# A change to a kernel

A Trainium2 kernel in raw Bass. Each change is traced through the code before it is run; then its result is given, and at the end why.

## The inputs

From the reference program:

~~~python
D_MODEL = 1024
BATCH = 1
SEQ = 256
DEPTH = 2
MLA_HEADS = 8
MLA_NOPE = 64
MLA_ROPE = 32
MLA_QK = MLA_NOPE + MLA_ROPE
MLA_V = 64
Q_LORA = 384
KV_LORA = 256
ROPE_THETA = 10000.0
Q_BLOCK = 128
MLA_WIDTH = MLA_HEADS * MLA_V
HG_HEADS = 4
HG_DK = 128
HG_DV = 128
HG_CHUNK = 32
HG_KW = HG_HEADS * HG_DK
HG_WIDTH = HG_HEADS * HG_DV
D_FF = -(-8 * D_MODEL // (3 * 256)) * 256
NORM_EPS = 1e-6
IN_SPLITS = (Q_LORA, KV_LORA, MLA_ROPE, HG_KW, HG_KW, HG_WIDTH, HG_WIDTH, D_MODEL, D_MODEL)
D_IN = sum(IN_SPLITS)
HEAD_DIM = 64
N_ATTN_HEADS = 8
N_KV_HEADS = 2
GQA_GROUP = N_ATTN_HEADS // N_KV_HEADS
ATTN_WIDTH = N_ATTN_HEADS * HEAD_DIM
KV_WIDTH = N_KV_HEADS * HEAD_DIM
ROPE_DIM = HEAD_DIM // 4
ROPE_THETA_2 = 500000.0
DILATED_PATTERNS = ((128, 1), (512, 4), (2048, 16))
ATTN_BLOCK = 128
SSM_HEAD_DIM = 64
SSM_HEADS = 16
SSM_INNER = SSM_HEADS * SSM_HEAD_DIM
SSM_GROUPS = 2
D_STATE = 128
CONV_WIDTH = 4
CHUNK = 128
CONV_CH = SSM_INNER + 2 * SSM_GROUPS * D_STATE
def setup_inputs(seed=0):
    out = dict(first_inputs(seed))
    for name, value in second_inputs(seed + 1).items():
        if name != "x":
            out[name + "_2"] = value
    return out
def setup_inputs(seed=0):
    import zlib
    import numpy as np
    out = dict(_drawn_inputs(seed))
    spreads = {}
    factors = {'mla_norm_cq': 8.0,
     'mla_norm_ckv': 8.0,
     'mla_q_norm': 8.0,
     'mla_k_norm': 8.0,
     'hg_out_norm': 3.833,
     'conv_b_2': 5.426,
     'ssm_norm_2': 14.013,
     'norm_ffn_2': 3.865,
     'final_norm_2': 8.146}
    for name, (base, spread) in spreads.items():
        noise = np.random.default_rng([zlib.crc32(name.encode()), seed]).standard_normal(out[name].shape)
        drawn = base * np.exp(spread * noise) if base else spread * noise
        out[name] = __import__('jax').numpy.asarray(drawn.astype(out[name].dtype))
    for name, factor in factors.items():
        out[name] = (out[name] * factor).astype(out[name].dtype)
    return out
~~~

## The kernel

This version passes the check below. Parts that the changes do not touch are left out, as marked.

~~~python
import math
from contextlib import ExitStack
import numpy as np
import concourse.bass as bass
from concourse import mybir
F32 = mybir.dt.float32
F32R = mybir.dt.float32r
I32 = mybir.dt.int32
U8 = mybir.dt.uint8
ALU = mybir.AluOpType
ACT = mybir.ActivationFunctionType
AX = mybir.AxisListType
P = 128
T = 256
NT = T // P
D = 1024
KD = D // P
DEPTH = 2
FF = 2816
FW = 256
FSTEPS = FF // FW
RING = 6
SLOT = 1024
QL, KVL, RA = 384, 256, 32
HA, NOPE, DQK, DV = 8, 64, 96, 64
# ... lines 26 to 28 left out
HB, HKV, DB = 8, 2, 64
RB = 16
SH, SP, SI, SN = 16, 64, 1024, 128
# ... lines 32 to 34 left out
XD = XBC + SH
# ... lines 36 to 45 left out
        self.k, self.layer = 0, None
    def begin(self, layer):
        self.layer = layer
    def mark(self, name=None):
        self.k += 1
        if name is not None:
            self.table[self.layer, name] = self.k
        return self.sem, 1
# ... lines 54 to 59 left out
    def at(self, layer, name):
        return self.sem, (self.old[layer, name] if self.old else 1)
    def now(self, layer):
        return self.sem, self.k
class Chunk:
    def __init__(self, name, weight, rows, col, ncols, nk, ktiles, stat, tile0, wide=False):
        self.name, self.weight, self.rows, self.col, self.ncols = name, weight, rows, col, ncols
        self.ktiles, self.stat, self.tile0, self.wide = ktiles, stat, tile0, wide
        self.slots = [(k, min(nk, ktiles - k)) for k in range(0, ktiles, nk)]
def plan_a():
    ch = {}
    def add(*args, **kw):
        ch[args[0]] = Chunk(*args, **kw)
# ... lines 73 to 112 left out
def plan_b():
    ch = {}
    def add(*args, **kw):
        ch[args[0]] = Chunk(*args, **kw)
    for i in range(3):
        add(f"qkv{i}", "w_in_2", D, 256 * i, 256, 4, KD, "h", 0)
    for i in range(4):
        add(f"xd{i}", "w_in_2", D, 1792 + 388 * i, 388, 2, KD, "h", 0)
    for i in range(2):
# ... lines 122 to 135 stand in the diff
    return ch, plan
class Order:
    def __init__(self, chunks, plan):
        self.chunks, self.plan = chunks, plan
        self.slot_no, self.turn, self.before, self.pair, self.pair_turn = {}, {}, {}, {}, {}
# ... lines 141 to 156 left out
        self.slots = self.ffn0 + 6 * FSTEPS
# ... lines 158 to 171 left out
CH_A, PLAN_A = plan_a()
CH_B, PLAN_B = plan_b()
ORD = (Order(CH_A, PLAN_A), Order(CH_B, PLAN_B))
READ_A = {"hq": ("act", "hq.t1"), "hf": ("act", "hf.t1"), "hi": ("act", "hi.t1"), "hg": ("act", "hg.t1")}
READ_A.update({f"{n}{i}": ("act", f"{n}{i}.t1") for n in ("mla", "uq", "ukv") for i in range(2)})
READ_A.update({f"gate{i}": ("act", f"gate{i}.t1") for i in range(4)})
READ_A.update({f"{n}{i}": ("dve", f"{n}{i}.t1") for n in ("pa", "pb", "wo") for i in range(2)})
READ_B = {f"qkv{i}": ("act", f"qkv{i}.t1") for i in range(3)}
# ... lines 180 to 190 stand in the diff
     "hgT0": ("h", 4, 2, 0.5), "hgT1": ("h", 6, 2, 0.5),
     **{f"yT{i}": ("h", 2 * i, 2, 0.5) for i in range(4)}},
    {"attT0": ("st", 0, 2, 1.0), "attT1": ("st", 2, 2, 1.0),
     **{f"ssT{i}": ("h", 2 * i, 2, 1.0) for i in range(4)}},
)
# ... lines 196 to 203 stand in the diff
BASE, SLOTS = {}, []
for _layer in LAYERS:
    BASE[_layer] = len(SLOTS)
    SLOTS += [(_layer, _s) for _s in range(ORD[_layer[0]].slots)]
# ... lines 208 to 213 left out
def build(nc, A, out, table):
    ctx = ExitStack()
    with ctx:
        def sb(name, shape, dt=F32):
            return ctx.enter_context(nc.sbuf_tensor(name, shape, dt))
        def sem(name):
            return ctx.enter_context(nc.semaphore(name))
# ... lines 221 to 227 left out
        w_lo = sb("w_lo", [P, RING, SLOT], F32R)
# ... lines 229 to 239 left out
        ssm = sb("ssm", [P, 352])
        rows = sb("rows", [P, P])
        conv = sb("conv", [P, 60])
        arena = sb("arena", [P, 26112])
        acc = [ctx.enter_context(nc.psum_tensor(f"acc{i}", [P, 512], F32)) for i in range(4)]
        misc = [ctx.enter_context(nc.psum_tensor(f"misc{i}", [P, 512], F32)) for i in range(4)]
        ident = const[:, C_ID:C_ID + P]
        tri = const[:, C_TRI:C_TRI + P]
        stat = {"h": (h_hi, h_lo), "st": (st_hi, st_lo)}
        def carve(at, *shape):
            v = arena[:, at:at + int(np.prod(shape))]
            names = "abcd"[:len(shape)]
            if len(shape) == 1:
                return v
            return v.rearrange(f"p ({' '.join(names)}) -> p {' '.join(names)}",
                               **{c: s for c, s in zip(names[1:], shape[1:])})
# ... lines 256 to 260 left out
        X = carve(4096, 2, 1024)
# ... lines 262 to 267 left out
        AT = carve(22528, HG, 3, P)
        sq = carve(14336, 2, 16, DQK)
        hdump = carve(14336, NT, HG, DK)
        zqkv = carve(4096, NT, 768)
        xd = carve(5632, NT, XD)
# ... lines 273 to 279 stand in the diff
        ys = carve(2048, NT, SI)
        qkT = (carve(14336, 16, T), carve(10784, HB + HKV, T))
        va = (carve(13312, NT, HA, DV), zqkv[:, :, 640:768].rearrange("p t (h d) -> p t h d", h=HKV))
        Sx = (carve(24064, 2, 512), carve(22852, 2, 512))
        PTx = (carve(25088, 2, 512), carve(23876, 2, 512))
        att = (carve(6144, NT, 512), carve(21828, NT, 512))
        oh = carve(7168, NT, 512)
        rope = (carve(24064, 4, 16, 16), carve(24900, 4, NT * 10, 8))
# ... lines 288 to 294 stand in the diff
        posf = ssm[:, 336:338]
        posi = sb("posi", [P, NT], I32)
        PE, AC, DV_, PO = (Progress(nc, ctx, n, table) for n in
# ... lines 298 to 301 left out
        landed = [sem(f"weights_landed{r}") for r in range(RING)]
# ... lines 303 to 308 left out
        def par_at(layer):
            block, l = layer
            return par_in, l * PARS[block] + (DEPTH * PARS[0] if block else 0) + PARS[block]
# ... lines 312 to 319 left out
        def bc(ap, shape):
            return ap.to_broadcast(shape)
# ... lines 322 to 408 left out
        def _(pe):
            def product(dst, st, k, t, rhs_hi, rhs_lo, first, last):
                hi, lo = st
                cols = slice(t * P, (t + 1) * P)
# ... lines 413 to 419 left out
            def run_slot(layer, name, i):
# ... lines 421 to 423 left out
                k0, nk = c.slots[i]
# ... lines 425 to 438 left out
                for kk in range(nk):
                    k = k0 + kk
                    if name == "qkv0" and k == 2:
                        shared(layer, "nT2")
                        shared(layer, "nT3")
                    if name == "qkv0" and k % 2 == 0:
                        pe.wait_ge(*DV_.at(layer, f"nT{k // 2}"))
                    if c.stat == "mix":
                        st, tile = (stat["st"], k) if k < 4 else (stat["h"], k - 4)
                    else:
                        st, tile = stat[c.stat], c.tile0 + k
                    for t in range(NT):
                        for half in range(2 if c.wide else 1):
                            n = 512 if c.wide else c.ncols
# ... lines 453 to 459 stand in the diff
                o = ORD[block]
                u = o.turn[name]
                if u >= 4:
# ... lines 463 to 468 left out
            def transposes(layer, name, blocks, n=P):
# ... lines 470 to 472 left out
                tr.then_inc(*PE.mark(name))
            def scores(layer, g):
# ... lines 475 to 479 left out
                for i, hd in enumerate(heads):
                    mm = pe.matmul(b[:, i * keys:(i + 1) * keys], qk[0:d, hd, nq * P:(nq + 1) * P],
                                   qk[0:d, HB + hd // group, 0:keys], start=True, stop=True)
                mm.then_inc(*PE.mark(f"S{g}"))
            def weigh(layer, g):
# ... lines 485 to 489 left out
                heads, nk = (range(4 * g, 4 * g + 4), 1) if g < 2 else (range(2 * g - 4, 2 * g - 2), 2)
                for i, hd in enumerate(heads):
                    for k in range(nk):
                        at = (i * nk + k) * P
                        mm = pe.matmul(b[:, i * 64:(i + 1) * 64], pt[:, at:at + P],
# ... lines 495 to 531 left out
            def shared_a(layer, name, kind, i):
# ... lines 533 to 560 left out
                elif name == "GX":
                    pe.wait_ge(*DV_.at(layer, "X8"))
                    b = bank_of(layer, name)
                    for hd in range(HG):
                        mm = pe.matmul(b[:, hd * P:(hd + 1) * P], X[:, 0, hd * T:hd * T + P],
                                       X[:, 0, hd * T + P:hd * T + T], start=True, stop=True)
                    mm.then_inc(*PE.mark(name))
                elif kind == "oH":
# ... lines 569 to 572 left out
                    for hd in range(HG):
                        cols = slice(hd * P, (hd + 1) * P)
                        if i == 0:
                            mm = pe.matmul(b[:, cols], AT[:, hd, 0, :], vh[:, 0, cols], start=True, stop=True)
                        else:
                            pe.matmul(b[:, cols], AT[:, hd, 2, :], vh[:, 0, cols], start=True, stop=False)
                            mm = pe.matmul(b[:, cols], AT[:, hd, 1, :], vh[:, 1, cols], start=False, stop=True)
                    mm.then_inc(*PE.mark(name))
# ... lines 581 to 591 left out
            def shared_b(layer, name, kind, i):
                if kind == "cvT":
                    pe.wait_ge(*par_at(layer))
                    b = bank_of(layer, name)
                    pe.transpose(b[:, 0:P], rows[:, :], ident).then_inc(*PE.mark(name))
                elif kind == "qkT":
                    if i == 0:
                        pe.wait_ge(*DV_.at(layer, "qk"))
# ... lines 600 to 607 stand in the diff
                    pe.wait_ge(*AC.at(layer, f"conv_silu{i % 2}"))
                    t, half = i // 2, i % 2
                    transposes(layer, name, [cv[:, 4 * half + k, t * P:(t + 1) * P] for k in range(4)])
                elif kind == "cb":
# ... lines 612 to 614 left out
                    pe.matmul(b[:, T:T + P], cv[:, 8 + i, P:T], cv[:, 10 + i, P:T], start=True, stop=True)\
                        .then_inc(*PE.mark(name))
                elif name == "cs":
# ... lines 618 to 621 left out
                    pe.matmul(b[:, 32:48], bc(tri[:, P - 1:P], [P, P]), dt_a[:, 0:16], start=True, stop=True)\
                        .then_inc(*PE.mark(name))
                elif kind == "cr":
                    b = bank_of(layer, name)
                    for n, (hd, t) in enumerate((hd, t) for hd in (2 * i, 2 * i + 1) for t in range(NT)):
                        a = dt_a[:, 16 * t + hd:16 * t + hd + 1]
                        mm = pe.matmul(b[:, n * P:(n + 1) * P], bc(a, [P, P]), tri, start=True, stop=True)
# ... lines 629 to 643 stand in the diff
                    transposes(layer, name, [ys[:, t, k * P:(k + 1) * P] for k in (2 * i, 2 * i + 1)
                                             for t in range(NT)])
                else:
                    raise ValueError(name)
            def feed_forward(layer):
                o = ORD[layer[0]]
                base = BASE[layer] + o.ffn0
                def gate_up(g, i, behind, between=None):
                    pe.wait_ge(*DV_.at(layer, behind))
                    banks = acc[0:2] if i == 0 else misc[2:4]
                    for q in range(4):
# ... lines 655 to 662 left out
                        for kk in range(2):
                            for t in range(NT):
                                at = kk * 512
                                mm = product(banks[t][:, :], stat["h"], 2 * q + kk, t,
# ... lines 667 to 669 left out
                        mm.then_inc(*PE.slot("used", g + q))
                def turn(i):
# ... lines 672 to 677 left out
                def half_down(g, i, half, tiles=range(NT)):
                    for t in tiles:
                        at = half * 512
                        mm = product(acc[2 * half + t][:, :], stat["st"], (g - base) % 2 + (2 if i == 10 else 0), t,
# ... lines 682 to 736 left out
        def _(act):
            split = [0]
            def split_until(layer, n):
                n = min(BASE[layer] + n, TOTAL)
                for g in range(split[0], n):
                    act.wait_ge(*landed_at(g))
                    if g >= RING:
                        act.wait_ge(*PE.of("used", g - RING))
                    w = words(g)
                    act.activation(w_hi[:, g % RING, 0:w], w_raw[:, g % RING, 0:w], ACT.Copy)\
                        .then_inc(*AC.slot("hi", g))
                split[0] = max(split[0], n)
            def wait_bank(layer, name):
                split_until(layer, ORD[layer[0]].before["misc", name] + LOOK)
                act.wait_ge(*PE.at(layer, name))
                return misc[ORD[layer[0]].turn[name] % 4]
# ... lines 753 to 759 left out
            def operand(layer, name):
                where, tile, n, scale = OPERANDS[layer[0]][name]
                b = wait_bank(layer, name)
                dst = stat[where][0][:, tile:tile + n, :].rearrange("p k t -> p (k t)")
                act.activation(dst, b[:, 0:n * T], ACT.Copy, scale=scale).then_inc(*AC.mark(f"hi.{name}"))
# ... lines 765 to 784 left out
            def softmax(layer, g, scale):
                block = layer[0]
                split_until(layer, ORD[block].before["misc", f"S{g}"] + LOOK)
                act.wait_ge(*DV_.at(layer, f"S{g}"))
                n, keys = (4, P) if g < 2 else (2, T)
                for i in range(n):
                    v = Sx[block][:, g % 2, i * keys:(i + 1) * keys]
                    c = (g % 4) * 4 + i
                    e = act.activation(v, v, ACT.Exp, scale=scale, bias=small[:, 144 + c:145 + c],
                                       accum_out=small[:, 160 + c:161 + c])
                    e.then_inc(*AC.mark(f"p{g}"))
            def turned_weights(layer, g):
                b = wait_bank(layer, f"PT{g}")
                if g >= 2:
                    act.wait_ge(*PE.at(layer, f"O{g - 2}"))
                act.activation(PTx[layer[0]][:, g % 2, :], b[:, :], ACT.Copy).then_inc(*AC.mark(f"PT{g}"))
# ... lines 801 to 828 left out
            def copy_product(layer, name, dst, func=ACT.Copy, rms=None):
                banks = wait_product(layer, name)
                n = ORD[layer[0]].chunks[name].ncols
                for t in range(NT):
                    scale = 1.0 if rms is None else inv(layer, rms, t)
                    act.activation(dst(t), banks[t][:, 0:n], func, scale=scale).then_inc(*AC.mark(f"{name}.t{t}"))
# ... lines 835 to 927 left out
            def body_b(layer):
                sc = float(DB) ** -0.5
                act.wait_ge(*par_at(layer))
# ... lines 931 to 934 left out
                act.wait_ge(*PO.at(layer, "r.nT"))
                for i in range(3):
                    copy_product(layer, f"qkv{i}", lambda t: zqkv[:, t, 256 * i:256 * i + 256], rms="x")
                for i in range(5):
                    b = wait_bank(layer, f"qkT{i}")
                    act.activation(qkT[1][0:DB, 2 * i:2 * i + 2, :].rearrange("p h t -> p (h t)"), b[0:DB, :],
                                   ACT.Copy).then_inc(*AC.mark(f"qkT{i}"))
                def mixed(i):
                    copy_product(layer, f"xd{i}", lambda t: xd[:, t, 388 * i:388 * i + 388], rms="x")
# ... lines 944 to 993 stand in the diff
                        c = M_HG + 2 * g + t
# ... lines 995 to 1024 stand in the diff
                feed_forward(layer)
            act.wait_ge(shifted, 1)
            act.activation(lbw[:, 0:8], lbw[:, 0:8], ACT.Exp).then_inc(lb_exp, 1)
# ... lines 1028 to 1040 left out
        def _(dve):
            split = [0]
            def split_until(layer, n):
                n = min(BASE[layer] + n, TOTAL)
                for g in range(split[0], n):
                    dve.wait_ge(*AC.of("hi", g))
                    w = words(g)
                    dve.tensor_tensor(w_lo[:, g % RING, 0:w], w_raw[:, g % RING, 0:w],
                                      w_hi[:, g % RING, 0:w].bitcast(F32), ALU.subtract)\
                        .then_inc(*DV_.slot("lo", g))
                split[0] = max(split[0], n)
            def wait_bank(layer, name):
                split_until(layer, ORD[layer[0]].before["misc", name] + LOOK)
                dve.wait_ge(*PE.at(layer, name))
                return misc[ORD[layer[0]].turn[name] % 4]
# ... lines 1056 to 1062 left out
            def operand(layer, name):
                where, tile, n, scale = OPERANDS[layer[0]][name]
                split_until(layer, ORD[layer[0]].before["misc", name] + LOOK)
                dve.wait_ge(*AC.at(layer, f"hi.{name}"))
                b = misc[ORD[layer[0]].turn[name] % 4]
                hi, lo = (s[:, tile:tile + n, :].rearrange("p k t -> p (k t)") for s in stat[where])
                dve.scalar_tensor_tensor(out=lo, in0=b[:, 0:n * T], scalar=scale, in1=hi.bitcast(F32),
                                         op0=ALU.mult, op1=ALU.subtract).then_inc(*DV_.mark(name))
# ... lines 1071 to 1097 left out
            def weighed(layer, g):
                block = layer[0]
                n, c = (4 if g < 2 else 2), (g % 4) * 4
                dve.wait_ge(*AC.at(layer, f"p{g}"))
                dve.reciprocal(small[:, 176 + c:176 + c + n], small[:, 160 + c:160 + c + n]).then_inc(*DV_.mark())
                b = wait_bank(layer, f"O{g}")
                dve.wait_ge(*DV_.now(layer))
                t, h0 = (0, 4 * g) if g < 2 else (1, 2 * g - 4)
                dst = att[block][:, t, h0 * 64:(h0 + n) * 64].rearrange("p (h d) -> p h d", h=n)
                r = small[:, 176 + c:176 + c + n].rearrange("p (h a) -> p h a", a=1)
                dve.tensor_tensor(dst, b[:, 0:n * 64].rearrange("p (h d) -> p h d", h=n), bc(r, [P, n, 64]), ALU.mult)\
                    .then_inc(*DV_.mark(f"O{g}"))
# ... lines 1110 to 1169 left out
            def body_a(layer):
# ... lines 1171 to 1287 left out
                for i in range(2):
                    banks = wait_product(layer, f"wo{i}")
# ... lines 1290 to 1293 left out
            def body_b(layer):
                sc = float(DB) ** -0.5
                dve.wait_ge(*par_at(layer))
                for i in range(1, 4):
                    norm_operand(layer, f"nT{i}")
                dve.memset(xc[:, :, 0:TAPS - 1], 0.0).then_inc(*DV_.mark("pad"))
                b = wait_bank(layer, "cvT0")
                dve.tensor_copy(conv[:, 0:48], b[:, 0:48]).then_inc(*DV_.mark("cvT0"))
                b = wait_bank(layer, "cvT1")
                dve.tensor_copy(conv[:, 48:60], b[:, 48:60]).then_inc(*DV_.mark("cvT1"))
                split_until(layer, ORD[1].chunk_end("qkv2") + LOOK)
                dve.wait_ge(*AC.at(layer, "qkv2.t1"))
                qk = zqkv[:, :, 0:640].rearrange("p t (h d) -> p t h d", h=10)
                cos, sin = (bc(v.rearrange("p (t a d) -> p t a d", t=NT, a=1), [P, NT, 10, 8]) for v in (cosb, sinb))
                dve.wait_ge(trig, 2)
                rotate(layer, qk[:, :, :, 0:8], qk[:, :, :, 8:16], cos, sin,
                       [rope[1][:, i, :, :].rearrange("p (t h) d -> p t h d", t=NT) for i in range(4)], "qk")
# ... lines 1311 to 1321 stand in the diff
                                                     in1=cv[:, k, :], op0=ALU.mult, op1=ALU.add)\
# ... lines 1323 to 1400 stand in the diff
                    dve.wait_ge(*PO.at(layer, f"r.s{g}"))
                    for t in range(NT):
                        c = RS + M_HG + 2 * g + t
                        v = ys[:, t, 512 * g:512 * g + 512]
# ... lines 1405 to 1433 stand in the diff
                for i in range(4):
                    norm_operand(layer, f"mT{i}")
                feed_forward(layer)
# ... lines 1437 to 1453 left out
            dve.tensor_tensor(lbw[:, 4:8], lbw[:, 4:8], lbw[:, 8:12], ALU.subtract).then_inc(shifted, 1)
# ... lines 1455 to 1497 left out
        def _(pool):
# ... lines 1499 to 1514 left out
            def body_a(layer):
                pool.wait_ge(*AC.at(layer, "ms.nT"))
                inverse_rms(layer, M_X, 2, None, 0)
                pool.wait_ge(*PO.now(layer))
                pool.tensor_tensor(small[:, RS + M_H:RS + M_H + 2], small[:, RS + M_X:RS + M_X + 2],
                                   halves[:, 0:2], ALU.mult).then_inc(*PO.mark("r.nT"))
                pool.wait_ge(*AC.at(layer, "ms.c"))
                inverse_rms(layer, M_CQ, 4, "r.c", 0)
                pool.wait_ge(*par_at(layer))
                for t in range(NT):
# ... lines 1525 to 1527 left out
                    pool.tensor_tensor(v, v, bc(g, [P, HG, DK]), ALU.mult).then_inc(*PO.mark("sgg"))
# ... lines 1529 to 1537 left out
                    inverse_rms(layer, c, 4, f"r.h{t}", 0)
                pool.wait_ge(*AC.at(layer, "ms.mT"))
                inverse_rms(layer, M_Y, 2, "r.mT", 0)
# ... lines 1541 to 1554 stand in the diff
                inverse_rms(layer, M_Y, 2, "r.mT", 1)
            pool.wait_ge(exponent, 1)
# ... lines 1557 to 1560 left out
            for t in range(NT):
                r = small[:, RS + t:RS + t + 1]
                pool.wait_ge(fin_ms, t + 1)
                pool.tensor_tensor(r, small[:, t:t + 1], epsilons[:, 16:17], ALU.add).then_inc(fin_r, 1)
# ... lines 1565 to 1573 left out
    for tile, at, keys in ((0, 0, P), (1, P, T)):
# ... lines 1575 to 1599 left out
def program(nc, arrays, table):
    A = {name: nc.dram_tensor(f"in_{name}", a.shape, mybir.dt.from_np(a.dtype), kind="ExternalInput").ap()
# ... lines 1602 to 1622 left out
~~~

## The check

Each version is built for the chip and then run in the instruction-level simulator with its race detector on. The run must end, and the outputs must be finite and agree with the reference within bounds. A version can fail by a data race, a semaphore race, a deadlock, NaN or inf, wrong values, a read of memory that it has not written, or a refusal by the build. The simulator fills memory that was never written with NaN and refuses most reads of bytes that still belong to an earlier tile.

## Change 1, to the kernel above

~~~diff
--- before.py
+++ after.py
@@ -122,14 +122,15 @@
         add(f"z{i}", "w_in_2", D, 768 + 512 * i, 512, 2, KD, "h", 0)
     for i in range(2):
         add(f"wo{i}", "w_out_2", 1536, 512 * i, 512, 2, 12, "mix", 0)
+        ch[f"wo{i}"].slots = [(k, 2) for k in (0, 2, 8, 10, 4, 6)]
     def whole(n):
         return [("slot", n, i) for i in range(len(ch[n].slots))]
     order = """
-        nT0 nT1 qkv0 nT2 nT3 qkv0 qkv1 qkv1 cvT0 cvT1 qkv2 qkv2 xd0 xd0 qkT0 qkT1 qkT2 qkT3 qkT4 xd0 S0 S1 xd0
-        xd1 PT0 S2 xd1 xT0 O0 PT1 S3 xd1 O1 PT2 S4 xd1 xd2 O2 PT3 S5 xd2 xT1 O3 PT4 xd2 xT2 O4 PT5 xd2 O5
-        xd3 attT0 attT1 xd3 xT3 xd3 xd3 z0 xT4 xT5 z0 z0 xsT0 xsT1 xsT2 xsT3 z0 z1 cb0 cb1 cs cr0 cr1
-        z1 y0 cr2 z1 y1 cr3 z1 y2 cr4 wo0 y3 cr5 wo0 y4 cr6 wo1 y5 cr7 ssT0 ssT1 wo1 y6 y7 wo0 wo0 wo1
-        ssT2 ssT3 wo1 wo0 wo0 wo1 mT0 mT1 wo1 mT2 mT3"""
+        nT0 nT1 qkv0 nT2 nT3 qkv0 qkv1 qkv1 cvT0 cvT1 qkv2 qkv2 xd3 xd3 qkT0 qkT1 qkT2 qkT3 qkT4 xd3 S0 S1 xd3
+        xd2 PT0 S2 xd2 xT5 O0 PT1 S3 xd2 O1 PT2 S4 xd2 xd1 O2 PT3 S5 xd1 xT4 O3 PT4 cs xd1 O4 PT5 xd1 O5
+        xd0 attT0 attT1 cr4 xd0 xT3 cr5 xT2 xd0 cr6 xd0 cb0 cb1 z1 xT1 xT0 z1 xsT1 xsT3 z1 z1 y4 cr7
+        z0 y5 cr0 xsT0 xsT2 z0 y6 cr1 z0 y7 cr2 z0 wo0 y0 cr3 wo0 y1 ssT2 ssT3 wo1 y2 wo1 y3
+        wo0 wo0 wo1 ssT0 ssT1 wo1 wo0 wo0 wo1 mT0 mT1 wo1 mT2 mT3"""
     slots = {n: whole(n) for n in ch}
     plan = [slots[n].pop(0) if n in ch else ("misc", n) for n in order.split()]
     assert not any(slots.values())
@@ -180,11 +181,12 @@
 READ_B.update({f"xd{i}": ("act", f"xd{i}.t1") for i in range(4)})
 READ_B.update({f"z{i}": ("act", f"z{i}.t1") for i in range(2)})
 READ_B.update({f"wo{i}": ("dve", f"wo{i}.t1") for i in range(2)})
-ACT_READS = ("hqT", "hfT", "qkT", "PT", "GX", "xT", "cr")
+ACT_READS = ("hqT", "hfT", "qkT", "PT", "GX", "xT", "xsT", "cr")
+PAIRS = (4, 5, 6, 7, 0, 1, 2, 3)
 def reader(block, name):
     if block == 0 and name.startswith("oH"):
         return "dve", name
-    return ("act" if name.startswith(ACT_READS) else "dve"), name
+    return ("act", f"xs{name[3:]}") if name.startswith("xsT") else ("act" if name.startswith(ACT_READS) else "dve", name)
 OPERANDS = (
     {"cT0": ("st", 0, 2, 1.0), "cT1": ("st", 2, 2, 1.0), "cT2": ("st", 4, 1, 1.0),
      "attT0": ("st", 0, 2, 1.0), "attT1": ("st", 2, 2, 1.0),
@@ -196,8 +198,8 @@
 NEEDS = (
     {**{("mla0", i): f"nT{i}" for i in range(4)}, ("uq0", 0): "cT1", ("ukv0", 0): "cT2", ("pa0", 0): "attT1",
      ("pb0", 0): "hgT1", **{("wo0", i): f"yT{i}" for i in range(4)}},
-    {("wo0", 0): "attT1", ("wo0", 2): "ssT1",
-     ("wo0", 4): "ssT3"},
+    {("wo0", 0): "attT1", ("wo0", 2): "ssT3",
+     ("wo0", 4): "ssT1"},
 )
 LOOK = RING - 1
 LAYERS = [(block, l) for block in range(2) for l in range(DEPTH)]
@@ -273,7 +275,6 @@
         xs = carve(5632, NT, SI)
         zs = carve(8736, NT, SI)
         xc = carve(13344, 12, T + TAPS - 1)
-        xdt = carve(13344, NT, SI)
         cv = carve(16452, 12, T)
         cbm = carve(19524, 2, 384)
         Ex = (carve(20292, 2, 384), carve(21060, 2, 384), carve(22852, 2, 384))
@@ -288,7 +289,7 @@
         prm = ssm[:, 0:48]
         dt_u, dt_m, dt_v, dt_a = (ssm[:, 48 + 32 * i:80 + 32 * i] for i in range(4))
         ea = ssm[:, 176:192]
-        cs = ssm[:, 192:240]
+        shift = ssm[:, 192:224]
         ncx = ssm[:, 240:256]
         cosb, sinb, angs = ssm[:, 256:272], ssm[:, 272:288], ssm[:, 288:304]
         turns_, wrap = ssm[:, 304:320], ssm[:, 320:336]
@@ -453,7 +454,8 @@
                             at = kk * c.ncols + half * 512
                             bank = 2 * (half if c.wide else o.pair[name]) + t
                             mm = product(acc[bank][:, 0:n], st, tile, t, w_hi[:, g % RING, at:at + n],
-                                         w_lo[:, g % RING, at:at + n], k == 0, k == c.ktiles - 1)
+                                         w_lo[:, g % RING, at:at + n], i == 0 and kk == 0,
+                                         i == len(c.slots) - 1 and kk == nk - 1)
                 mm.then_inc(*PE.slot("used", g))
             def bank_of(layer, name):
                 block = layer[0]
@@ -600,8 +602,7 @@
                     transposes(layer, name, [zqkv[:, t, hd * DB:hd * DB + DQK] for hd in (2 * i, 2 * i + 1)
                                              for t in range(NT)], DQK)
                 elif kind == "xT":
-                    if i != 2:
-                        pe.wait_ge(*AC.at(layer, f"xd{(0, 1, 1, 2, 3, 3)[i]}.t1"))
+                    pe.wait_ge(*AC.at(layer, f"xd{(0, 0, 1, 1, 2, 3)[i]}.t1"))
                     transposes(layer, name, [xd[:, t, k * P:(k + 1) * P] for k in (2 * i, 2 * i + 1)
                                              for t in range(NT)])
                 elif kind == "xsT":
@@ -629,15 +630,17 @@
                     mm.then_inc(*PE.mark(name))
                 elif kind == "y":
                     pe.wait_ge(*DV_.at(layer, f"M{i}"))
+                    if i in (0, 4):
+                        pe.wait_ge(*AC.at(layer, f"xs{2 + i // 4}"))
                     b = bank_of(layer, name)
                     for u in range(2):
                         hd = 2 * i + u
-                        E = Ex[i % 3][:, u, :]
+                        E = Ex[PAIRS.index(i) % 3][:, u, :]
                         cols = slice(hd * SP, (hd + 1) * SP)
-                        pe.matmul(b[:, u * SP:(u + 1) * SP], E[:, 0:P], xdt[:, 0, cols], start=True, stop=True)
+                        pe.matmul(b[:, u * SP:(u + 1) * SP], E[:, 0:P], xs[:, 0, cols], start=True, stop=True)
                         at = P + u * SP
-                        pe.matmul(b[:, at:at + SP], E[:, P:2 * P], xdt[:, 0, cols], start=True, stop=False)
-                        mm = pe.matmul(b[:, at:at + SP], E[:, 2 * P:3 * P], xdt[:, 1, cols], start=False, stop=True)
+                        pe.matmul(b[:, at:at + SP], E[:, P:2 * P], xs[:, 0, cols], start=True, stop=False)
+                        mm = pe.matmul(b[:, at:at + SP], E[:, 2 * P:3 * P], xs[:, 1, cols], start=False, stop=True)
                     mm.then_inc(*PE.mark(name))
                 elif kind == "ssT":
                     pe.wait_ge(*DV_.at(layer, f"ys{i // 2}"))
@@ -944,50 +947,22 @@
                 def channels(i):
                     b = wait_bank(layer, f"xT{i}")
                     act.activation(xc[:, 2 * i:2 * i + 2, TAPS - 1:], b[:, :].rearrange("p (k t) -> p k t", k=2),
-                                   ACT.Copy).then_inc(*AC.mark(f"xT{i}"))
+                                   ACT.Copy).then_inc(*AC.mark())
+                    if i == 5:
+                        act.wait_ge(*DV_.at(layer, "cvT1"))
+                    for k in (2 * i, 2 * i + 1):
+                        act.activation(cv[:, k, :], b[:, (k % 2) * T:(k % 2 + 1) * T], ACT.Identity,
+                                       scale=conv[:, 36 + k:37 + k], bias=conv[:, 48 + k:49 + k])\
+                            .then_inc(*AC.mark(f"xT{i}"))
                 def conv_silu(g):
-                    act.wait_ge(*DV_.at(layer, f"conv{2 * g + 1}"))
+                    act.wait_ge(*DV_.at(layer, f"conv{2 * g}"))
                     act.activation(cv[:, 4 * g:4 * g + 4, :], cv[:, 4 * g:4 * g + 4, :], ACT.Silu)\
                         .then_inc(*AC.mark(f"conv_silu{g}"))
-                softmax(layer, 0, sc)
-                softmax(layer, 1, sc)
-                mixed(0)
-                act.wait_ge(*DV_.at(layer, "pad"))
-                turned_weights(layer, 0)
-                softmax(layer, 2, sc)
-                channels(0)
-                turned_weights(layer, 1)
-                softmax(layer, 3, sc)
-                turned_weights(layer, 2)
-                softmax(layer, 4, sc)
-                mixed(1)
-                turned_weights(layer, 3)
-                softmax(layer, 5, sc)
-                channels(1)
-                turned_weights(layer, 4)
-                channels(2)
-                turned_weights(layer, 5)
-                mixed(2)
-                operand(layer, "attT0")
-                operand(layer, "attT1")
-                channels(3)
-                mixed(3)
-                channels(4)
-                channels(5)
-                act.wait_ge(*DV_.at(layer, "dt_u"))
-                act.activation(dt_v, dt_v, ACT.Exp).then_inc(*AC.mark())
-                act.activation(ea, prm[:, 16:32], ACT.Exp).then_inc(*AC.mark())
-                act.wait_ge(*AC.now(layer))
-                act.activation(dt_v, dt_v, ACT.Ln, bias=1.0).then_inc(*AC.mark("dt_ln"))
-                conv_silu(0)
-                conv_silu(1)
-                for i in range(4):
+                def turned_states(i):
                     t, half = i // 2, i % 2
                     b = wait_bank(layer, f"xsT{i}")
                     act.activation(xs[:, t, 512 * half:512 * half + 512], b[:, :], ACT.Copy)\
                         .then_inc(*AC.mark(f"xs{i}"))
-                conv_silu(2)
-                copy_product(layer, "z0", lambda t: zs[:, t, 0:512], ACT.Silu, "x")
                 def group_squares(g):
                     act.wait_ge(*DV_.at(layer, f"ysz{g}"))
                     for t in range(NT):
@@ -995,30 +970,80 @@
                         act.activation(zs[:, t, 512 * g:512 * g + 512], ys[:, t, 512 * g:512 * g + 512], ACT.Square,
                                        scale=(SI // 2) ** -0.5,
                                        accum_out=small[:, c:c + 1]).then_inc(*AC.mark(f"ms.s{g}"))
-                for hp in range(SH // 2):
-                    if hp == 4:
-                        copy_product(layer, "z1", lambda t: zs[:, t, 512:1024], rms="x")
+                def decays(hp):
+                    j = PAIRS.index(hp)
                     b = wait_bank(layer, f"cr{hp}")
-                    act.wait_ge(*DV_.at(layer, f"cr{hp}"))
-                    E = Ex[hp % 3]
+                    if j == 0:
+                        act.wait_ge(*DV_.at(layer, "cs"))
+                    if j >= 3:
+                        act.wait_ge(*PE.at(layer, f"y{PAIRS[j - 3]}"))
+                    E = Ex[j % 3]
                     for u in range(2):
-                        act.activation(E[:, u, P:2 * P], b[:, (2 * u + 1) * P:(2 * u + 2) * P], ACT.Exp,
-                                       bias=ncx[:, 2 * hp + u:2 * hp + u + 1]).then_inc(*AC.mark(f"cr{hp}"))
-                    both = E.rearrange("p u (b t) -> p u b t", b=3)
-                    for c in (0, 2):
-                        act.activation(both[:, :, c, :], both[:, :, c, :], ACT.Exp).then_inc(*AC.mark(f"ex{hp}"))
-                    if hp == 5:
-                        split_until(layer, ORD[1].before["misc", "cr6"] + LOOK)
-                        group_squares(0)
+                        hd = 2 * hp + u
+                        for part, src, bias in ((0, 2 * u, shift[:, hd:hd + 1]), (1, 2 * u + 1, ncx[:, hd:hd + 1]),
+                                                (2, 2 * u + 1, shift[:, 16 + hd:17 + hd])):
+                            act.activation(E[:, u, part * P:(part + 1) * P], b[:, src * P:(src + 1) * P], ACT.Exp,
+                                           bias=bias).then_inc(*AC.mark(f"cr{hp}"))
+                softmax(layer, 0, sc)
+                softmax(layer, 1, sc)
+                mixed(3)
+                act.wait_ge(*DV_.at(layer, "pad"))
+                turned_weights(layer, 0)
+                softmax(layer, 2, sc)
+                channels(5)
+                turned_weights(layer, 1)
+                softmax(layer, 3, sc)
+                turned_weights(layer, 2)
+                softmax(layer, 4, sc)
+                mixed(2)
+                turned_weights(layer, 3)
+                softmax(layer, 5, sc)
+                act.wait_ge(*DV_.at(layer, "dt_u"))
+                act.activation(dt_v, dt_v, ACT.Exp).then_inc(*AC.mark())
+                act.activation(ea, prm[:, 16:32], ACT.Exp).then_inc(*AC.mark())
+                act.wait_ge(*AC.now(layer))
+                act.activation(dt_v, dt_v, ACT.Ln, bias=1.0).then_inc(*AC.mark("dt_ln"))
+                channels(4)
+                act.wait_ge(*DV_.at(layer, "dt"))
+                act.activation(dt_v, dt_m, ACT.Ln).then_inc(*AC.mark("log_dt"))
+                turned_weights(layer, 4)
+                turned_weights(layer, 5)
+                mixed(1)
+                operand(layer, "attT0")
+                operand(layer, "attT1")
+                decays(4)
+                channels(3)
+                decays(5)
+                channels(2)
+                decays(6)
+                mixed(0)
+                conv_silu(2)
+                channels(1)
+                channels(0)
+                conv_silu(1)
+                turned_states(1)
+                turned_states(3)
+                conv_silu(0)
+                copy_product(layer, "z1", lambda t: zs[:, t, 512:1024], ACT.Silu, "x")
+                decays(7)
+                decays(0)
+                turned_states(0)
+                turned_states(2)
+                decays(1)
+                split_until(layer, ORD[1].before["misc", "cr2"] + LOOK)
+                group_squares(1)
+                decays(2)
+                copy_product(layer, "z0", lambda t: zs[:, t, 0:512], rms="x")
+                decays(3)
+                operand(layer, "ssT2")
+                operand(layer, "ssT3")
+                split_until(layer, ORD[1].before["misc", "y3"] + LOOK)
+                act.wait_ge(*AC.at(layer, "z0.t1"))
+                for t in range(NT):
+                    act.activation(zs[:, t, 0:512], zs[:, t, 0:512], ACT.Silu).then_inc(*AC.mark("z0_silu"))
+                group_squares(0)
                 operand(layer, "ssT0")
                 operand(layer, "ssT1")
-                split_until(layer, ORD[1].before["misc", f"y{SH // 2 - 1}"] + LOOK)
-                act.wait_ge(*AC.at(layer, "z1.t1"))
-                for t in range(NT):
-                    act.activation(zs[:, t, 512:1024], zs[:, t, 512:1024], ACT.Silu).then_inc(*AC.mark("z1_silu"))
-                group_squares(1)
-                operand(layer, "ssT2")
-                operand(layer, "ssT3")
                 for i in range(4):
                     norm_operand(layer, f"mT{i}")
                 squares(layer, "mT")
@@ -1311,11 +1336,9 @@
                 def convolve(i):
                     split_until(layer, ORD[1].before["misc", f"xT{i}"] + LOOK)
                     dve.wait_ge(*AC.at(layer, f"xT{i}"))
-                    for k in (2 * i, 2 * i + 1):
-                        dve.tensor_scalar(cv[:, k, :], xc[:, k, 3:3 + T], conv[:, 36 + k:37 + k],
-                                          conv[:, 48 + k:49 + k], ALU.mult, ALU.add).then_inc(*DV_.mark())
                     for tap in range(3):
-                        dve.wait_ge(*DV_.now(layer))
+                        if tap:
+                            dve.wait_ge(*DV_.now(layer))
                         for k in (2 * i, 2 * i + 1):
                             dve.scalar_tensor_tensor(out=cv[:, k, :], in0=xc[:, k, tap:tap + T],
                                                      scalar=conv[:, 12 * tap + k:12 * tap + k + 1],
@@ -1323,78 +1346,68 @@
                                 .then_inc(*DV_.mark(f"conv{i}"))
                 row_max(layer, 0, sc)
                 row_max(layer, 1, sc)
-                row_max(layer, 2, sc)
-                weighed(layer, 0)
-                row_max(layer, 3, sc)
-                convolve(0)
-                weighed(layer, 1)
-                row_max(layer, 4, sc)
-                weighed(layer, 2)
-                row_max(layer, 5, sc)
-                weighed(layer, 3)
-                convolve(1)
-                weighed(layer, 4)
-                weighed(layer, 5)
-                operand(layer, "attT0")
-                operand(layer, "attT1")
-                convolve(2)
-                convolve(3)
                 split_until(layer, ORD[1].chunk_end("xd3") + LOOK)
                 dve.wait_ge(*AC.at(layer, "xd3.t1"))
                 v3 = [v.rearrange("p (t h) -> p t h", t=NT) for v in (dt_u, dt_m, dt_v, dt_a)]
                 one_row = prm[:, 0:16].rearrange("p (a h) -> p a h", a=1)
                 dve.tensor_tensor(v3[0], xd[:, :, XBC:XD], bc(one_row, [P, NT, 16]), ALU.add).then_inc(*DV_.mark())
                 dve.wait_ge(*DV_.now(layer))
-                dve.tensor_scalar(dt_m, dt_u, 0.0, None, ALU.max).then_inc(*DV_.mark())
                 dve.tensor_scalar(dt_a, dt_u, -1.0, None, ALU.mult).then_inc(*DV_.mark())
                 dve.wait_ge(*DV_.now(layer))
                 dve.tensor_tensor(dt_v, dt_u, dt_a, ALU.min).then_inc(*DV_.mark("dt_u"))
-                convolve(4)
+                row_max(layer, 2, sc)
+                weighed(layer, 0)
+                row_max(layer, 3, sc)
+                convolve(5)
+                weighed(layer, 1)
+                row_max(layer, 4, sc)
+                weighed(layer, 2)
+                row_max(layer, 5, sc)
+                weighed(layer, 3)
                 dve.wait_ge(*AC.at(layer, "dt_ln"))
-                dve.tensor_tensor(dt_m, dt_m, dt_v, ALU.add).then_inc(*DV_.mark("dt"))
+                dve.scalar_tensor_tensor(out=dt_m, in0=dt_u, scalar=1e-37, in1=dt_v, op0=ALU.max, op1=ALU.add)\
+                    .then_inc(*DV_.mark("dt"))
                 dve.wait_ge(*DV_.now(layer))
                 ea3 = bc(ea.rearrange("p (a h) -> p a h", a=1), [P, NT, 16])
                 dve.scalar_tensor_tensor(out=v3[3], in0=v3[1], scalar=-1.0, in1=ea3, op0=ALU.mult, op1=ALU.mult)\
                     .then_inc(*DV_.mark("dt_a"))
-                convolve(5)
-                for i in range(4):
-                    t, half = i // 2, i % 2
-                    split_until(layer, ORD[1].before["misc", f"xsT{i}"] + LOOK)
-                    dve.wait_ge(*AC.at(layer, f"xs{i}"))
-                    b = misc[ORD[1].turn[f"xsT{i}"] % 4]
-                    r = dt_m[:, 16 * t + 8 * half:16 * t + 8 * half + 8].rearrange("p (h a) -> p h a", a=1)
-                    dve.tensor_tensor(xdt[:, t, 512 * half:512 * half + 512].rearrange("p (h d) -> p h d", h=8),
-                                      b[:, :].rearrange("p (h d) -> p h d", h=8), bc(r, [P, 8, SP]), ALU.mult)\
-                        .then_inc(*DV_.mark(f"xsT{i}"))
+                convolve(4)
+                weighed(layer, 4)
+                b = wait_bank(layer, "cs")
+                dve.wait_ge(*AC.at(layer, "log_dt"))
+                dve.tensor_tensor(shift, dt_v, b[:, 0:32], ALU.subtract).then_inc(*DV_.mark())
+                dve.wait_ge(*DV_.now(layer))
+                dve.tensor_tensor(ncx, shift[:, 0:16], b[:, 32:48], ALU.add).then_inc(*DV_.mark("cs"))
+                weighed(layer, 5)
+                operand(layer, "attT0")
+                operand(layer, "attT1")
+                convolve(3)
+                convolve(2)
                 for g in range(2):
                     b = wait_bank(layer, f"cb{g}")
                     dve.tensor_tensor(cbm[:, g, 0:P], b[:, 0:P], tri, ALU.mult).then_inc(*DV_.mark())
                     dve.tensor_copy(cbm[:, g, P:2 * P], b[:, P:2 * P]).then_inc(*DV_.mark())
                     dve.tensor_tensor(cbm[:, g, 2 * P:3 * P], b[:, 2 * P:3 * P], tri, ALU.mult)\
                         .then_inc(*DV_.mark(f"cb{g}"))
-                b = wait_bank(layer, "cs")
-                dve.tensor_copy(cs, b[:, 0:48]).then_inc(*DV_.mark("cs"))
-                dve.wait_ge(*DV_.now(layer))
-                dve.tensor_tensor(ncx, cs[:, 32:48], cs[:, 0:16], ALU.subtract).then_inc(*DV_.mark())
                 def head_pair_out(hp):
                     b = wait_bank(layer, f"y{hp}")
-                    cols = slice(2 * hp * SP, (2 * hp + 2) * SP)
-                    dve.tensor_tensor(ys[:, :, cols], b[:, 0:T].rearrange("p (t c) -> p t c", t=NT), xs[:, :, cols],
-                                      ALU.add).then_inc(*DV_.mark(f"y{hp}"))
-                def exponents(hp):
-                    b = wait_bank(layer, f"cr{hp}")
-                    if hp >= 3:
-                        dve.wait_ge(*PE.at(layer, f"y{hp - 3}"))
                     for u in range(2):
                         hd = 2 * hp + u
-                        for t in range(NT):
-                            dve.tensor_scalar(Ex[hp % 3][:, u, 2 * t * P:(2 * t + 1) * P],
-                                              b[:, (2 * u + t) * P:(2 * u + t + 1) * P],
-                                              cs[:, 16 * t + hd:16 * t + hd + 1], 0.0, ALU.subtract, ALU.min)\
-                                .then_inc(*DV_.mark(f"cr{hp}"))
+                        cols = slice(hd * SP, (hd + 1) * SP)
+                        src = b[:, 0:T].rearrange("p (t c) -> p t c", t=NT)[:, :, u * SP:(u + 1) * SP]
+                        dve.scalar_tensor_tensor(out=ys[:, :, cols], in0=xs[:, :, cols],
+                                                 scalar=prm[:, 32 + hd:33 + hd], in1=src, op0=ALU.mult, op1=ALU.add)\
+                            .then_inc(*DV_.mark(f"y{hp}"))
+                def weighted_decays(hp):
+                    E = Ex[PAIRS.index(hp) % 3]
+                    dve.wait_ge(*AC.at(layer, f"cr{hp}"))
+                    dve.wait_ge(*DV_.at(layer, f"cb{hp // 4}"))
+                    g = cbm[:, hp // 4, :].rearrange("p (a k) -> p a k", a=1)
+                    dve.scalar_tensor_tensor(out=E, in0=E, scalar=3.0e38, in1=bc(g, [P, 2, 384]), op0=ALU.min,
+                                             op1=ALU.mult).then_inc(*DV_.mark(f"M{hp}"))
                 def times_silu(g):
                     dve.wait_ge(*DV_.now(layer))
-                    dve.wait_ge(*AC.at(layer, ("z0.t1", "z1_silu")[g]))
+                    dve.wait_ge(*AC.at(layer, ("z0_silu", "z1.t1")[g]))
                     v, z = (u[:, :, 512 * g:512 * g + 512] for u in (ys, zs))
                     dve.tensor_tensor(v, v, z, ALU.mult).then_inc(*DV_.mark(f"ysz{g}"))
                 def normalised(g):
@@ -1405,29 +1418,36 @@
                         dve.scalar_tensor_tensor(out=v, in0=v, scalar=small[:, c:c + 1],
                                                  in1=gains[:, G_SSM + 512 * g:G_SSM + 512 * g + 512],
                                                  op0=ALU.mult, op1=ALU.mult).then_inc(*DV_.mark(f"ys{g}"))
-                exponents(0)
-                dve.wait_ge(*PO.at(layer, "xsd"))
-                for hp in range(SH // 2):
-                    if hp + 1 < SH // 2:
-                        exponents(hp + 1)
-                    dve.wait_ge(*AC.at(layer, f"ex{hp}"))
-                    g = cbm[:, hp // 4, :].rearrange("p (a k) -> p a k", a=1)
-                    dve.tensor_tensor(Ex[hp % 3], Ex[hp % 3], bc(g, [P, 2, 384]), ALU.mult)\
-                        .then_inc(*DV_.mark(f"M{hp}"))
-                    if hp >= 1 and hp < SH // 2 - 1:
-                        head_pair_out(hp - 1)
-                    if hp == 4:
-                        times_silu(0)
-                    if hp == 5:
-                        normalised(0)
+                convolve(1)
+                weighted_decays(4)
+                convolve(0)
+                weighted_decays(5)
+                weighted_decays(6)
+                split_until(layer, ORD[1].before["misc", "y4"] + LOOK)
+                head_pair_out(4)
+                weighted_decays(7)
+                split_until(layer, ORD[1].before["misc", "y5"] + LOOK)
+                head_pair_out(5)
+                weighted_decays(0)
+                split_until(layer, ORD[1].before["misc", "y6"] + LOOK)
+                head_pair_out(6)
+                weighted_decays(1)
+                head_pair_out(7)
+                times_silu(1)
+                weighted_decays(2)
+                normalised(1)
+                split_until(layer, ORD[1].before["misc", "y0"] + LOOK)
+                head_pair_out(0)
+                weighted_decays(3)
+                head_pair_out(1)
+                operand(layer, "ssT2")
+                operand(layer, "ssT3")
+                head_pair_out(2)
+                head_pair_out(3)
+                times_silu(0)
+                normalised(0)
                 operand(layer, "ssT0")
                 operand(layer, "ssT1")
-                head_pair_out(SH // 2 - 2)
-                head_pair_out(SH // 2 - 1)
-                times_silu(1)
-                normalised(1)
-                operand(layer, "ssT2")
-                operand(layer, "ssT3")
                 for i in range(2):
                     banks = wait_product(layer, f"wo{i}")
                     residual(layer, [(i, t, banks[t]) for t in range(NT)], [f"wo{i}.t{t}" for t in range(NT)])
@@ -1541,14 +1561,7 @@
             def body_b(layer):
                 pool.wait_ge(*AC.at(layer, "ms.nT"))
                 inverse_rms(layer, M_X, 2, "r.nT", 1)
-                pool.wait_ge(*par_at(layer))
-                for i in range(4):
-                    t, half = i // 2, i % 2
-                    pool.wait_ge(*AC.at(layer, f"xs{i}"))
-                    v = xs[:, t, 512 * half:512 * half + 512].rearrange("p (h d) -> p h d", h=8)
-                    dsk = prm[:, 32 + 8 * half:40 + 8 * half].rearrange("p (h a) -> p h a", a=1)
-                    pool.tensor_tensor(v, v, bc(dsk, [P, 8, SP]), ALU.mult).then_inc(*PO.mark("xsd"))
-                for g in range(2):
+                for g in (1, 0):
                     pool.wait_ge(*AC.at(layer, f"ms.s{g}"))
                     inverse_rms(layer, M_HG + 2 * g, 2, f"r.s{g}", 1)
                 pool.wait_ge(*AC.at(layer, "ms.mT"))
~~~

### Trace

1. Hunks, in order.
 - Plan: `wo{i}.slots` becomes (0,2),(2,2),(8,2),(10,2),(4,2),(6,2). The order runs xd3..xd0, z1, z0, cr4..7 then cr0..3, and y likewise.
 - `reader`: xsT banks are freed by ACT's `xs{i}`. `PAIRS` is added. `NEEDS` swaps ssT3 and ssT1.
 - Buffers: `xdt` and `cs` go; `shift` is ssm 192:224.
 - `run_slot`: start and stop flags follow slot position.
 - PE: xT always waits on an xd; y reads `xs`, uses `Ex[PAIRS.index(i) % 3]` and waits on xs2 or xs3.
 - ACT: `channels` also writes `cv`; `decays` writes all of E with a bias; new sequence.
 - DVE: no tap-3 multiply, `shift`, `weighted_decays`, D skip in `head_pair_out`, new sequence.
 - Pool: `xsd` goes; groups run in order (1, 0).

2. Plan counts. Slots: qkv0-2 two each; xd3, xd2, xd1, xd0, z1, z0 four each; wo0 = 2+2+2 and wo1 = 2+2+2. That is six each, so `assert not any(slots.values())` holds. Every misc name of the old list appears once, so the bank turns that follow are unchanged.

3. wo operands. Slot 2 has k=8,9, so h tiles 4,5, and slot 3 has h tiles 6,7: ssT2 and ssT3. `("wo0", 2): "ssT3"` fits. Slots 4,5 take h tiles 0..3, covered by `("wo0", 4): "ssT1"`. wo1's slot 2 comes after wo0's slot 2 on PE. Start falls at `i == 0 and kk == 0`, stop at slot 5, kk=1. With the old test, stop would fall on k=11 in slot 3; the new test is needed and right. The loading lines are left out.

4. Is h overwritten while z0 still reads it? z0's last slot precedes ssT2 on PE, and ACT's `operand` waits for PE's ssT2. MATMULs complete in program order, as the Trainium skill's TensorE page says, so that is ordered.

5. xT sources. xd chunks are 388 wide: 0-387, 388-775, 776-1163, 1164-1551. xT5 (1280-1535) waits on xd3. xT4 (1024-1279) waits on xd2, written after xd3. xT3 (768-1023) needs xd1 and xd2 and waits on the later, xd1. xT2 waits on xd1; xT1 and xT0 wait on xd0. All are covered.

6. `xs` (5632..7680) aliases `xd` (5632..8736). `turned_states(1)` writes first, after PE's xsT1, which follows xT0, the last xT. The dt columns at 7168..7184 are read by DVE before `dt_u`, and ACT waits on `dt_u` much earlier. Closed.

7. Removed waits. Dropping `xsd` removes Pool's in-place multiply, so nothing else writes xs. y4 reads t0 and t1 of half 1, written as xs1 then xs3; `xs{2 + i // 4}` gives xs3. y0 gets xs2, after xs0. DVE's read of xs comes behind PE's y. Closed.

8. Ex reuse. Indices j=0..7 are hp 4,5,6,7,0,1,2,3. decays(7), j=3, waits for y4; decays(0) for y5; decays(2), j=6, for y7; decays(3), j=7, for y0. Each y waits on its M, so DVE's in-place write is ordered too. Ex2 at 22852 overlaps Sx: decays(6) follows `turned_weights(5)`, which waits for PT5, the last reader of Sx. `weighted_decays` waits for all six marks, since `at` gives the last.

9. Convolution. ACT writes cv with scale `conv[:,36+k]` and bias `conv[:,48+k]`. Both are DVE-written, and i=5 runs first with a wait on `cvT1`. The first tap needs no DVE wait because `AC.at(xT{i})` covers both cv writes. `conv_silu(g)` waits on `conv{2*g}`, which in descending order is the later of the pair.

10. Maths. The cr bank has parts 2u and 2u+1. shift = log dt - cs, and ncx = shift0 + total0. E then holds dt·exp(cr-cs), replacing xdt. `max(dt_u, 1e-37)` keeps Ln finite. The D skip uses `prm[:, 32+hd]` with [P,2,64] operands and only one PSUM input. `dt_v` is rewritten by ACT only after `dt`, which read it.

11. The old `min 0` before Exp is gone. Where `tri` is zero cr-cs is positive, so Exp may overflow to inf. DVE's `min 3.0e38` comes before the product with cbm, and 3e38·0 = 0, so no NaN arises. The intermediate inf never reaches a matmul. Whether the check objects to a transient inf is not shown.

12. Deadlock through bank turns and splits. Turns: cs 28, attT0 32, cr4 34, xT3 35, cr6 38, cb0 39, xT0 42, xsT1 43, y4 45, cr7 46, cr0 48, xsT0 49, y6 51, cr2 54, y0 55, ssT2 58.
 - First: DVE now waits for `xd3.t1` before row_max(2). ACT's mixed(3) follows softmax(1), which needs only row_max(1). PE's xd3 ends right after S1. No cycle.
 - Middle: DVE waits for `dt_ln` after weighed(3). O3 has 16 slots before it, so DVE needs hi 20, and ACT reaches dt_ln before channels(4) splits to 20. ACT's dt_ln needs only dt_u; channels(4) then splits and needs only used 14. ACT waits for `dt` afterwards, when DVE can get there. Closed.
 - weighed(4) needs hi 21, from PT5's split (used 15). weighed(5) needs hi 22, from mixed(1).
 - cb0 needs hi 26, from mixed(0), ahead of conv_silu(2).

13. Late part. DVE's y4 needs hi 30, from the z1 copy; y5 needs hi 31, from decays(0); y6 needs 32, from decays(1). y7 needs 33 before `times_silu(1)`, and ACT's explicit split to cr2 gives it before `group_squares(1)`. y0 needs 35, from decays(3), which waits for PE's cr3 and y0. y1 needs 36, from operand ssT2. y2 and y3 need 37 and 38, from the split to y3, ahead of `group_squares(0)`. wo1's first slot needs z0 read, and that copy is before decays(3). cr2 at turn 54 needs xs2 (50), already done. No cycle.

14. Pool waits for ms.s1 then ms.s0, the order in which ACT produces them. ssT2 waits for ys1 and ssT0 for ys0.

15. Suspicion: prm and gains are now read later by group 0, after `ys1`. The wait guarding the next layer's parameter load is in left-out lines, so it cannot be decided; it is the main unseen risk.

16. Weighing. No printed line yields a fault. The riskiest new access is ACT's rewrite of Ex, closed by `act.wait_ge(*PE.at(layer, f"y{PAIRS[j - 3]}"))`. Remaining doubt lies in the parameter reload and the transient inf. The forecast is that the version passes.

Verdict before the run: it passes the check (chance of passing: 77 in 100).

### Result

The version produced NaN or inf.

~~~text
NonfiniteError: dt.float32@misc2_set+256:[[512, 128], [1, 128]]_acted has 10 nonfinite elements, 0.06103515625%
~~~

## Trying a fix

Step 11: misc2 at +256 is a `cr` bank, source block `2 * u` with u = 1 (`cr4` comes first); `_acted` marks the Exp result, ten of 16,384 elements overflowing. Clamping must precede Exp: Relu of `cs - cr`, then Exp of its negative plus log dt, all on ACT.

~~~diff
--- before.py
+++ after.py
@@ -981,8 +981,18 @@
                     for u in range(2):
                         hd = 2 * hp + u
-                        for part, src, bias in ((0, 2 * u, shift[:, hd:hd + 1]), (1, 2 * u + 1, ncx[:, hd:hd + 1]),
-                                                (2, 2 * u + 1, shift[:, 16 + hd:17 + hd])):
-                            act.activation(E[:, u, part * P:(part + 1) * P], b[:, src * P:(src + 1) * P], ACT.Exp,
-                                           bias=bias).then_inc(*AC.mark(f"cr{hp}"))
+                        for t in range(NT):
+                            act.activation(E[:, u, 2 * t * P:(2 * t + 1) * P],
+                                           b[:, (2 * u + t) * P:(2 * u + t + 1) * P], ACT.Relu, scale=-1.0,
+                                           bias=shift[:, 16 * t + hd:16 * t + hd + 1]).then_inc(*AC.mark())
+                        act.activation(E[:, u, P:2 * P], b[:, (2 * u + 1) * P:(2 * u + 2) * P], ACT.Exp,
+                                       bias=ncx[:, hd:hd + 1]).then_inc(*AC.mark())
+                    act.wait_ge(*AC.now(layer))
+                    for u in range(2):
+                        hd = 2 * hp + u
+                        for t in range(NT):
+                            v = E[:, u, 2 * t * P:(2 * t + 1) * P]
+                            act.activation(v, v, ACT.Exp, scale=-1.0,
+                                           bias=dt_v[:, 16 * t + hd:16 * t + hd + 1])\
+                                .then_inc(*AC.mark(f"cr{hp}"))
                 softmax(layer, 0, sc)
                 softmax(layer, 1, sc)
@@ -1376,7 +1386,9 @@
                 b = wait_bank(layer, "cs")
                 dve.wait_ge(*AC.at(layer, "log_dt"))
-                dve.tensor_tensor(shift, dt_v, b[:, 0:32], ALU.subtract).then_inc(*DV_.mark())
+                dve.tensor_copy(shift, b[:, 0:32]).then_inc(*DV_.mark())
                 dve.wait_ge(*DV_.now(layer))
-                dve.tensor_tensor(ncx, shift[:, 0:16], b[:, 32:48], ALU.add).then_inc(*DV_.mark("cs"))
+                dve.tensor_tensor(ncx, dt_v[:, 0:16], shift[:, 0:16], ALU.subtract).then_inc(*DV_.mark())
+                dve.wait_ge(*DV_.now(layer))
+                dve.tensor_tensor(ncx, ncx, b[:, 32:48], ALU.add).then_inc(*DV_.mark("cs"))
                 weighed(layer, 5)
                 operand(layer, "attT0")
~~~

Relu leaves a nonnegative number, so each diagonal-block Exp yields at most dt, and causal entries keep their value. The middle block was already bounded and keeps `ncx`. `AC.now` orders Relu before Exp; `dt_v` stays unchanged after `log_dt`, and the `cs` wait covers it. No new cross-engine wait arises, and the last `cr` mark still releases the bank. Remaining risks are the larger mark counts, left-out parameter waits, and a hidden later race or deadlock; a pass is likely. Chance of passing: 80 in 100.

The patched version failed with a data race.

~~~text
RaceCondition: Single-core race (core 0)
WRITE(h_hi) without proper synchronization with prior op READ(h_hi) which is PE instruction #4496, but this WRITE is only synchronized with PE instructions through #4494.
Prior Instruction I-6515 :  PE Matmult out=[dt.float32@acc0_set:[[512, 128], [1, 512]]] in=[dt.float32r@w_lo_set+3072:[[6144, 128], [1, 512]], dt.float32r@h_hi_set+512:[[2048, 128], [1, 128]]] start_tensor_calc=False stop_tensor_calc=False tile_size=(128, 128) tile_position=(0, 0) 
Current Instruction I-11111 : ACT Activation wait:S[tensor_steps]>=525 out=[dt.float32r@h_hi_set+512:[[2048, 128], [1, 256]]] in=[dt.float32@misc1_set:[[512, 128], [1, 256]], 0, dt.float32@gcol_set+10:[[16, 128], [1, 1]], 0] func=ActivationFunctionType.Copy  update:S[scalar_steps]++1
~~~

### A second try, on top of the first

The run shows the first fault gone and another one that it hid. ACT writes `h_hi` from 512, 256 wide, out of misc1: tiles 2 and 3, which is `mT1` (turn 65, misc1). The PE read, at 512 for t = 0 into acc0, is neither a start nor a stop. Change 1 puts (6, 2) last in `wo{i}.slots`, and k = 6 is h tile 2. The plan ends `wo1 mT0 mT1 wo1`, so `wo1`'s last slot reads those tiles after PE's `mT1`, the only step ACT awaits; wrong values could follow too. Step 3 missed this; formerly that slot held k = 10 and 11. `mT1` must follow the slot. `mT0` writes tiles 0 and 1, last read one slot earlier; `mT2` and `mT3` follow all slots. Moving one name leaves slot and load order alone.

~~~diff
--- before.py
+++ after.py
@@ -131,5 +131,5 @@
         xd0 attT0 attT1 cr4 xd0 xT3 cr5 xT2 xd0 cr6 xd0 cb0 cb1 z1 xT1 xT0 z1 xsT1 xsT3 z1 z1 y4 cr7
         z0 y5 cr0 xsT0 xsT2 z0 y6 cr1 z0 y7 cr2 z0 wo0 y0 cr3 wo0 y1 ssT2 ssT3 wo1 y2 wo1 y3
-        wo0 wo0 wo1 ssT0 ssT1 wo1 wo0 wo0 wo1 mT0 mT1 wo1 mT2 mT3"""
+        wo0 wo0 wo1 ssT0 ssT1 wo1 wo0 wo0 wo1 mT0 wo1 mT1 mT2 mT3"""
     slots = {n: whole(n) for n in ch}
     plan = [slots[n].pop(0) if n in ch else ("misc", n) for n in order.split()]
~~~

PE's `mT1` now follows every `wo1` matmul, so ACT's wait on it covers the reads of tiles 2 and 3. Misc turns stay as they were. The split before `mT1` grows by one slot, and that needs only a ring slot PE has already used, so no cycle appears. The last `wo1` slot's words are split while DVE handles `wo0`. A later parameter-reload race in left-out lines remains possible, as do wrong values; a pass is likelier. Chance of passing: 77 in 100.

The patched version passed the check.

The pass confirms both patches together; neither was tested alone with the other fault absent, and the patched version was not run on a chip. The second cures the overwrite, giving up `mT1`'s place ahead of `wo1`'s last slot. "must follow" is too strong: ending `wo1.slots` on (10, 2) could also serve, if `NEEDS` also made the `wo1` slot that then reads h tiles 0..3 first wait for `ssT1`. "split while DVE handles `wo0`" is late: `operand(layer, "ssT1")` already reaches that slot. The write that the message names, "256 wide", is tile 2 alone and not "tiles 2 and 3". That `mT1` also writes tile 3 is inferred, since `norm_operand` is in left-out lines.

## Why change 1 failed

The rule for the first fault comes from the message, which names the result of an activation and not an output, together with the stated check, which lists NaN or inf as a failure. An inf on the way fails, even if `op0=ALU.min` and the zeros of `tri` remove it later. Before the change, `exponents` applied `ALU.subtract, ALU.min` with 0.0 ahead of the Exp. On a chip, min then times zero would likely give 0, so only the checker objects; not run there.

The second fault has another rule. A wait on PE's transposes covers the matmuls issued before them and none issued later, so a tile may be overwritten on that wait only if its last reader comes first in the plan. The old slot order met this without a wait of its own: its last slot read tiles that only `mT3` rewrites, and `mT3` came after it. Reordering `wo{i}.slots` changed the last reader and left the end of the plan as it was.

The trace in hindsight. Step 11 went wrong. It found the cause, "Exp may overflow to inf", then closed it with "DVE's `min 3.0e38` comes before the product with cbm" and called the check's view of a transient inf "not shown". The stated check lists "NaN or inf" as a failure of its own, so that was a risk to weigh and not to set aside. The clamp follows the ACT write, so it cannot protect that write.

Step 3 listed which h tiles each `wo` slot reads and checked that they were ready, but did not ask who rewrites them next. Step 4 asked that question for z0 and not for `wo1`. Step 16 then found that "No printed line yields a fault", ranked the rewrite of Ex first and forecast a pass. The finding was false: the Exp without a clamp and the plan that puts `mT1` ahead of `wo1`'s last slot are both printed.

Step 15's doubt about the parameter reload rests on unprinted lines; the patched version still reads `prm` in `head_pair_out` and passed, so no fault is shown there.

To carry over. When a change moves a clamp from before an Exp to after it, check the Exp's own output at the masked positions, since this check rejects an inf on the way even where a later min and a zero mask remove it. When it reorders the slots of a product, check also that the last reader of each operand tile still comes before the step that its next writer waits for.
